# A change to a kernel

A Trainium2 kernel in raw Bass. Each change is traced through the code before it is run; then its result is given, and at the end why.

## The inputs

From the reference program:

~~~python
D_MODEL = 1024
BATCH = 1
SEQ = 256
DEPTH = 2
N_EVEN = (DEPTH + 1) // 2
N_ODD = DEPTH // 2
D_FF = 2816
NORM_EPS = 1e-6
ATTN_HEADS = 8
HEAD_DIM = 64
ATTN_WIDTH = ATTN_HEADS * HEAD_DIM
ROT_DIM = HEAD_DIM // 4
ROPE_THETA = 500000.0
MOBA_BLOCK = 256
MOBA_TOPK = 3
MOBA_Q_CHUNK = 32
LRU_WIDTH = 512
LRU_HEADS = 8
LRU_HEAD_DIM = LRU_WIDTH // LRU_HEADS
LRU_CONV = 4
LRU_C = 8.0
AB_IN = 3 * ATTN_WIDTH + 2 * LRU_WIDTH
AB_OUT = ATTN_WIDTH + LRU_WIDTH
SC_WIDTH = D_MODEL
SC_CONV = 3
DEPTH_2 = 1
GRID_W = 64
CTX_LEN = 256
MIX_WIDTH = D_MODEL
FOURIER_HEAD_DIM = 64
FOURIER_WIDTH = MIX_WIDTH // 4
FOURIER_HEADS = FOURIER_WIDTH // FOURIER_HEAD_DIM
SSD_WIDTH = MIX_WIDTH - FOURIER_WIDTH
SSD_HEAD_DIM = 64
SSD_HEADS = SSD_WIDTH // SSD_HEAD_DIM
SSD_GROUPS = 4
SSD_STATE = 128
GROUP_STATE = SSD_GROUPS * SSD_STATE
CONV_WIDTH = 3
CHUNK = 128
N_MOD = 9
MACARON_WEIGHT = 0.5
EPS = 1e-6
CONV_DIM = GROUP_STATE + SSD_WIDTH + GROUP_STATE
_drawn_inputs = setup_inputs
def setup_inputs(seed=0):
    out = dict(first_inputs(seed))
    for name, value in second_inputs(seed + 1).items():
        if name != "x":
            out[name + "_2"] = value
    return out
def setup_inputs(seed=0):
    import zlib
    import numpy as np
    out = dict(_drawn_inputs(seed))
    spreads = {}
    factors = {'lru_gate_a_b': 27.893,
     'lru_gate_x_b': 8.0,
     'ctx_2': 35.912,
     'ada_b_2': 3.429,
     'ffn1_norm_pre_2': 2.83,
     'ffn1_norm_post_2': 3.506,
     'conv_b_2': 8.0,
     'd_skip_2': 30.123,
     'ffn2_norm_pre_2': 3.141,
     'ffn2_norm_post_2': 3.976,
     'c_ctx_2': 4.283}
    for name, (base, spread) in spreads.items():
        noise = np.random.default_rng([zlib.crc32(name.encode()), seed]).standard_normal(out[name].shape)
        drawn = base * np.exp(spread * noise) if base else spread * noise
        out[name] = jnp.asarray(drawn.astype(out[name].dtype))
    for name, factor in factors.items():
        out[name] = (out[name] * factor).astype(out[name].dtype)
    return out
~~~

## The kernel

This version passes the check below. Parts that the changes do not touch are left out, as marked.

~~~python
from contextlib import ExitStack
import numpy as np
import concourse.bass as bass
from concourse import mybir
F32 = mybir.dt.float32
F32R = mybir.dt.float32r
ACT = mybir.ActivationFunctionType
ALU = mybir.AluOpType
AX = mybir.AxisListType
P = 128
D = 1024
KT = D // P
# ... lines 13 to 19 stand in the diff
HEADS, HD = 8, 64
HALF_ROT = HD // 8
LRU_W = 512
LT = LRU_W // P
LRU_CONV = 4
LRU_C = 8.0
SC_CONV = 3
# ... lines 27 to 29 left out
GW = SSD_W // SSD_G
HPG = SSD_H // SSD_G
FOURIER = 256
XBC_T = (512 + SSD_W + 512) // P
CM_T, XS_T, BM_T = 0, 4, 10
NDT = 2 * SSD_H
N_MOD = 9
EPS = 1e-6
# ... lines 38 to 46 stand in the diff
for _name, _n in PHASES:
    BASE[_name] = NSLOT
    NSLOT += _n
SUB = [name for name, _ in PHASES]
FFNS = [s for s, name in enumerate(SUB) if "ffn" in name]
# ... lines 52 to 57 left out
EARLY = [s for s in range(1, len(SUB)) if SOURCE[s] != s - 1]
READY = [s for s in EARLY if s in FFNS and s - 1 in FFNS]
LEFT = {s: 2 if s in WITH_POST else 0 for s in range(len(SUB))}
NORMS = [("pre", 0, t) for t in range(TT)]
for _s in range(len(SUB)):
# ... lines 63 to 67 left out
for _s in range(len(SUB)):
# ... lines 69 to 72 left out
X_NEW_N = {s: 2 * TT * (i + 1) for i, s in enumerate(WITH_POST)}
FIRST_N = {}
# ... lines 75 to 85 stand in the diff
        def sem(name):
            return stack.enter_context(nc.semaphore(name))
        raw = sb("raw", [P, RING, SLOT])
        w_hi = sb("w_hi", [P, RING, SLOT], F32R)
        w_lo = sb("w_lo", [P, RING, SLOT], F32R)
        hT_hi = sb("hT_hi", [P, KT, TOK], F32R)
        hT_lo = sb("hT_lo", [P, KT, TOK], F32R)
        actT_hi = sb("actT_hi", [P, 2, TOK], F32R)
        actT_lo = sb("actT_lo", [P, 2, TOK], F32R)
# ... lines 95 to 99 left out
        shift_row = sb("shift_row", [P, D])
        post_row = sb("post_row", [P, D])
        mod_row = sb("mod_row", [P, D])
# ... lines 103 to 107 left out
        arena = sb("arena", [P, 13580])
        ident = sb("ident", [P, P])
        lru_cols = sb("lru_cols", [P, LT, 8])
        rope = sb("rope", [P, TT, 2, HALF_ROT])
        sc_cols = sb("sc_cols", [P, KT, SC_CONV])
        ssd_cols = sb("ssd_cols", [P, XBC_T, 4])
        ssd_rows = sb("ssd_rows", [P, 2 * NDT + SSD_H])
        ssd_norm = sb("ssd_norm", [P, SSD_W])
        tri = sb("tri", [P, 2, TT, TOK])
# ... lines 117 to 125 stand in the diff
        neg_a = sb("neg_a", [P, NDT])
# ... lines 127 to 131 left out
        gu = stack.enter_context(nc.psum_tensor("gu", [P, TT, 512], F32))
        tp = stack.enter_context(nc.psum_tensor("tp", [P, TT, 512], F32))
        def part(at, *shape):
            n = int(np.prod(shape))
            v = arena[:, at:at + n]
            if len(shape) == 2:
                v = v.rearrange("p (a b) -> p a b", a=shape[0])
# ... lines 139 to 148 stand in the diff
        gelu = part(2060, LT, TOK)
# ... lines 150 to 161 left out
        causal = mod_row[:, 0:3 * P]
        lru_tmp = mod_row[:, 384:416].rearrange("p (q i) -> p q i", q=8)
        soft = mod_row[:, 416:480].rearrange("p (q h t) -> p q h t", q=4, h=HEADS)
        gate_bd = shift_row[:].rearrange("p (g i c) -> p g i c", g=2, i=LT)
# ... lines 166 to 184 left out
        landed = [sem(f"landed_{r}") for r in range(RING)]
        hi_ready, lo_ready, slot_used = sem("hi_ready"), sem("lo_ready"), sem("slot_used")
        consts, late_consts, c_loaded, ctx_loaded, x_loaded, stored = sem("consts"), sem("late_consts"), sem("c_loaded"), sem("ctx_loaded"), sem("x_loaded"), sem("stored")
        row_pre, row_post, pre_mod, post_mod = sem("row_pre"), sem("row_post"), sem("pre_mod"), sem("post_mod")
        halves = sem("halves")
        ssq_ready, rstd_ready, x_new, xn_ready = sem("ssq_ready"), sem("rstd_ready"), sem("x_new"), sem("xn_ready")
        hT_psum, hT_hi_ready, hT_lo_ready = sem("hT_psum"), sem("hT_hi_ready"), sem("hT_lo_ready")
        first_tok = sem("first_tok")
# ... lines 193 to 200 stand in the diff
        lru_tanh, lru_decay, lru_ratio, lru_root, rec_ready = sem("lru_tanh"), sem("lru_decay"), sem("lru_ratio"), sem("lru_root"), sem("rec_ready")
        roped, qkT_psum, qkT_hi, qkT_lo = sem("roped"), sem("qkT_psum"), sem("qkT_hi"), sem("qkT_lo")
        scores_done, masked_ready, exp_ready = sem("scores_done"), sem("masked_ready"), sem("exp_ready")
        expT_psum, expT_ready, attn_psum, attn_ready = sem("expT_psum"), sem("expT_ready"), sem("attn_psum"), sem("attn_ready")
        sc_gate, sc_mixed = sem("sc_gate"), sem("sc_mixed")
        dt_z, dt_exp, dta_ready, a_exp = sem("dt_z"), sem("dt_exp"), sem("dta_ready"), sem("a_exp")
        p_psum, p_ready, p_arg, p_exp = sem("p_psum"), sem("p_ready"), sem("p_arg"), sem("p_exp")
        pads, xbc_evac, conv_done, xbc_ready = sem("pads"), sem("xbc_evac"), sem("conv_done"), sem("xbc_ready")
        tokT_psum, tok_ready, xdt_ready = sem("tokT_psum"), sem("tok_ready"), sem("xdt_ready")
        state_psum, state_ready, wide_ready = sem("state_psum"), sem("state_ready"), sem("wide_ready")
        four_psum, four_ready = sem("four_psum"), sem("four_ready")
        yoff_psum, yoff_used, cb_psum, cb_ready = sem("yoff_psum"), sem("yoff_used"), sem("cb_psum"), sem("cb_ready")
# ... lines 213 to 219 stand in the diff
            return ctx_x if s in CTX else x
        def dn_bank(b):
# ... lines 222 to 229 stand in the diff
            return dn_bank(p % 4) if turn else any_bank([4, 5, 0, 1, 2][p])
        def in_bank(s, t, half):
            return gu[:, half, :] if t and SUB[s] in APART else tp[:, half, :]
        def half_of(half):
            return slice(half * D // 2, (half + 1) * D // 2)
        x_cols = dn[:, :, :].rearrange("p t d -> p (t d)")
# ... lines 236 to 252 stand in the diff
            sp.wait_ge(stored, 16 * TT)
        def slot_landed(eng, n, it=0):
            eng.wait_ge(landed[n % RING], 16 * (n // RING + 1) + 16 * it)
        @block.tensor
        def _(pe):
            def transposed(s, t):
                if t and SUB[s] not in APART:
                    pe.wait_ge(hT_lo_ready, 2 * (TT * s + t))
                for half in range(2):
                    pe.wait_ge(xn_ready, 2 * (TT * s + t) + half + 1)
                    for q in range(4):
                        k = 4 * half + q
                        m = pe.transpose(in_bank(s, t, half)[:, q * P:(q + 1) * P], xn[:, t, k * P:(k + 1) * P], ident[:])
                    m.then_inc(hT_psum, 1)
# ... lines 267 to 291 left out
            def down_slot(n, a_hi, a_lo, k, tiles, start, stop, it=0, used=True):
                pe.wait_ge(lo_ready, n + 1 + RING * it)
                r = n % RING
                for t in tiles:
                    for half in range(2):
                        c = slice(512 * half, 512 * (half + 1))
                        for q, (a, w) in enumerate(((a_hi, w_hi), (a_lo, w_hi), (a_hi, w_lo))):
                            m = pe.matmul(dn[:, t, c], a[:, k, t * P:(t + 1) * P], w[:, r, c],
                                          start=start and q == 0, stop=stop and q == 2)
                        if stop and (half == 0 or not used):
                            m.then_inc(first_tok, 1)
                if used:
                    m.then_inc(slot_used, 1)
            def out_proj(n, order, parts, first=True):
# ... lines 306 to 308 left out
                for t in range(TT):
# ... lines 310 to 327 stand in the diff
            def first_slots(s, n0, between=None):
# ... lines 329 to 343 left out
            def ffn(s, n0):
                c0 = FFNS.index(s) * STEPS
                end = LAST[s] - 2
                def act_transposed(c, it=0, bank=tp[:, 0, :]):
                    pe.wait_ge(act_ready, TT * (c + 1) + TT * it)
                    for t in range(TT):
                        for kk in range(2):
                            m = pe.transpose(bank[:, kk * TOK + t * P:kk * TOK + (t + 1) * P],
                                             act_tok[:, t, kk * P:(kk + 1) * P], ident[:])
                    m.then_inc(actT_psum, 1)
                def gate_up(n, r=0):
                    for si in range(4):
                        wide_slot(n + si, si, range(TT), gu, it=r)
                def down(n, c, first=False, r=0, it=0):
# ... lines 358 to 415 stand in the diff
                down_slot(end + 1, a_hi, a_lo, 1, [0], False, True, used=False)
# ... lines 417 to 420 left out
            def ab(s, n0):
# ... lines 422 to 578 left out
            def ssd(s, n0):
# ... lines 580 to 662 left out
                out_proj(n0 + 25, range(2, KT), [MIX0["ssd"] + MIX_SSD] * KT, first=False)
# ... lines 664 to 671 stand in the diff
        def _(act):
            def copy(o, i, done, **kw):
                act.activation(o, i, ACT.Copy, **kw).then_inc(done, 1)
# ... lines 675 to 681 left out
            def after_slots(n, count, it=0):
                for q in range(count):
                    upper(n + q + RING, it)
# ... lines 685 to 695 left out
            def in_squares(s, tiles=range(TT)):
                for t in tiles:
                    for half in range(2):
                        if SOURCE[s] is not None:
                            act.wait_ge(x_new, X_NEW_N[SOURCE[s]] - 2 * TT + 2 * t + half + 1)
                        else:
                            act.wait_ge(ctx_loaded if s in CTX else x_loaded, 16)
                        c = half_of(half)
                        act.activation(xn[:, t, c], stream_of(s)[:, t, c], ACT.Square, scale=1.0 / D ** 0.5,
                                       accum_out=ssq[:, t, half:half + 1]).then_inc(ssq_ready, 1)
            def in_upper(s, tiles=range(TT)):
                for t in tiles:
                    for half in range(2):
# ... lines 709 to 719 stand in the diff
                    act.wait_ge(actT_psum, c + 1 + it)
                    copy(o[:, 0:2, :], bank.rearrange("p (k c) -> p k c", k=2), actT_hi_ready)
                def gate(t):
                    act.activation(silu[:, t, :], gu[:, t, 0:FS], ACT.Silu).then_inc(silu_ready, 1)
                def gates(n, r=0):
                    act.wait_ge(slot_used, n + 4 + RING * r)
                    gate(0)
                    gate(1)
                def step(j, it=0):
# ... lines 729 to 739 left out
                    elif j == STEPS - 1:
                        after_slots(n + 3, 2)
                        act_upper(c0 + STEPS - 1, o=last_act(s)[0])
# ... lines 743 to 765 stand in the diff
                else:
# ... lines 767 to 769 left out
                    act.wait_ge(slot_used, n0 + 4)
                    gate(1)
                after_slots(n0 + 3, 1)
# ... lines 773 to 793 stand in the diff
                    for i in range(LT):
                        act.activation(o[:, i, :], dn[:, g, i * TOK:(i + 1) * TOK], ACT.Sigmoid,
                                       bias=lru_cols[:, i, 5 + g:6 + g]).then_inc(gates_ready, 1)
# ... lines 797 to 802 left out
            def ab(s, n0):
                act.wait_ge(late_consts, ALL_LATE)
                act.wait_ge(lam_z, 1)
                act.activation(lru_tmp[:, 1, :], lru_tmp[:, 1, :], ACT.Exp).then_inc(lam_exp, 1)
                after_slots(n0, 4)
# ... lines 808 to 814 stand in the diff
                    copy(lx[:, 2 * pair:2 * pair + 2, LRU_CONV - 1:],
                         dn[:, 0, pair * 512:(pair + 1) * 512].rearrange("p (i c) -> p i c", i=2), ab_evac)
                for pair in range(2):
                    after_slots(n0 + 8 + 2 * pair, 2)
                    act.wait_ge(slot_used, n0 + 8 + 2 * pair + 2)
# ... lines 820 to 924 left out
            def ssd(s, n0):
# ... lines 926 to 969 left out
                for t in range(TT):
# ... lines 971 to 974 left out
# ... lines 975 to 984 stand in the diff
# ... lines 985 to 1003 left out
        def _(dve):
            steps = [0]
            def then(ins):
                steps[0] += 1
                ins.then_inc(dve_step, 1)
                dve.wait_ge(dve_step, steps[0])
# ... lines 1010 to 1016 left out
            def after_slots(n, count, it=0):
                for q in range(count):
                    rest(n + q + RING, it)
# ... lines 1020 to 1048 left out
            def normalised(s, tiles=range(TT)):
                for t in tiles:
                    dve.wait_ge(rstd_ready, NORM_N["pre", s, t])
                    if s in MOD:
                        dve.wait_ge(pre_mod, PRE_MOD_N[s])
                    else:
                        dve.wait_ge(row_pre, PRE_DMA_N[s])
                    for half in range(2):
                        c = half_of(half)
                        m = dve.scalar_tensor_tensor(xn[:, t, c], stream_of(s)[:, t, c], rstd[:, t:t + 1], pre_row[:, c],
                                                     ALU.mult, ALU.mult)
                        if s in MOD:
                            then(m)
                            m = dve.tensor_tensor(xn[:, t, c], xn[:, t, c], shift_row[:, c], ALU.add)
                        m.then_inc(xn_ready, 1)
# ... lines 1064 to 1069 left out
            def log1p(tiles):
# ... lines 1071 to 1075 left out
                then(dve.tensor_scalar(acc, s2, 1.0 / 17, None, ALU.mult))
# ... lines 1077 to 1095 stand in the diff
                    dve.wait_ge(actT_hi_ready, c + 1 + it)
                    lower(o[1][:, 0:2, :], bank.rearrange("p (k c) -> p k c", k=2), o[0][:, 0:2, :], actT_lo_ready)
# ... lines 1098 to 1100 left out
                def gates(c, it=0):
                    gated(c, 0, it)
# ... lines 1103 to 1111 stand in the diff
                        act_lower(c0 + STEPS - 1, bank=gu[:, 0, :])
                        in_lower(s + 1, [1])
                    elif j == STEPS - 1:
                        after_slots(n + 3, 2)
                        act_lower(c0 + STEPS - 1, o=last_act(s))
# ... lines 1117 to 1139 stand in the diff
                    after_slots(n0 + 2, 2)
# ... lines 1141 to 1145 left out
                if s == TAIL:
                    dve.wait_ge(p_exp, 1)
                    then(dve.tensor_tensor(exp_p[:, :, :], exp_p[:, :, :], dt[:, :, :], ALU.mult))
# ... lines 1149 to 1169 stand in the diff
                then(dve.tensor_scalar(lru_tmp[:, 0, :], lam, -1.0, None, ALU.mult))
# ... lines 1171 to 1174 left out
                then(dve.scalar_tensor_tensor(lru_tmp[:, 5, :], lru_tmp[:, 4, :], 2.0, lru_tmp[:, 5, :], ALU.mult, ALU.add))
# ... lines 1176 to 1182 stand in the diff
                for j in range(LRU_CONV):
# ... lines 1184 to 1333 left out
            def ssd(s, n0):
# ... lines 1335 to 1397 left out
                for t in range(TT):
# ... lines 1399 to 1401 left out
                    dve.wait_ge(mix_hi, MIX0["ssd"] + 3 + 2 * t)
# ... lines 1403 to 1411 stand in the diff
            rest(2)
# ... lines 1413 to 1431 left out
        def _(pool):
            steps = [0]
            def then(ins):
                steps[0] += 1
                ins.then_inc(pool_step, 1)
                pool.wait_ge(pool_step, steps[0])
            def inverse_root(kind, s, t):
                eps = EPS / 0.25 if kind == "post" and s in FFNS else EPS
                c = slice(t + (2 if kind == "post" else 0), t + (2 if kind == "post" else 0) + 1)
                pool.wait_ge(ssq_ready, 2 * NORM_N[kind, s, t] - 1)
                pool.tensor_scalar(ms[:, c], ssq[:, c, 0], eps, None, ALU.add).then_inc(pool_step, 1)
                pool.wait_ge(ssq_ready, 2 * NORM_N[kind, s, t])
                steps[0] += 1
                pool.wait_ge(pool_step, steps[0])
# ... lines 1446 to 1458 stand in the diff
                    pool.wait_ge(pre_mod, PRE_MOD_N[s])
            def rows_out(s):
# ... lines 1461 to 1481 stand in the diff
            for s, name in enumerate(SUB):
                if s in EARLY and s - 1 in WITH_POST:
                    pool.wait_ge(x_new, X_NEW_N[s - 1])
                if s in WITH_POST:
# ... lines 1486 to 1506 stand in the diff
                    for t in range(TT):
# ... lines 1508 to 1511 left out
                if s in WITH_POST:
                    for t in range(TT):
# ... lines 1514 to 1522 stand in the diff
    return w.reshape(KT, P, -1, P).transpose(2, 1, 0, 3).reshape(-1, SLOT)
# ... lines 1524 to 1527 left out
def swiglu_slots(w_gate, w_up, w_down):
    slots = []
    for j in range(STEPS):
        c = slice(j * FS, (j + 1) * FS)
        slots.append(wide(np.concatenate([w_gate[:, c], w_up[:, c]], axis=1)))
        if j:
            slots.append(w_down[(j - 1) * FS:j * FS])
    slots.append(w_down[(STEPS - 1) * FS:])
    return slots
def mixed_columns(w, which):
    return np.concatenate([columns(w[:, c:c + P]) for c in which])
def kernel(x, ffn1_w_gate, ffn1_w_up, ffn1_w_down, ffn2_w_gate, ffn2_w_up, ffn2_w_down, norm_pre,
# ... lines 1540 to 1544 left out
           ffn2_w_gate_2, ffn2_w_up_2, ffn2_w_down_2):
# ... lines 1546 to 1561 stand in the diff
        "ctx_ffn": first,
# ... lines 1563 to 1571 left out
    stream = np.concatenate([w for name, _ in PHASES for w in phases[name]])
# ... lines 1573 to 1579 left out
    pre, post = (np.stack([norms[name][q] for name in SUB]) for q in range(2))
# ... lines 1581 to 1586 left out
    def tiles(v):
        return np.moveaxis(v.reshape(*v.shape[:-1], -1, P), (-1, -2), (0, 1))
    lru_cols = np.concatenate([tiles(lru_conv_w[0])] + [tiles(v.reshape(1, LRU_W)) for v in
                              (lru_conv_b[0], lru_gate_a_b[0], lru_gate_x_b[0], lru_lambda[0])], axis=2)
# ... lines 1591 to 1596 left out
    by_tile = lambda m: m.reshape(TT, P, TOK).transpose(1, 0, 2)
    small_arrays = {
# ... lines 1599 to 1603 left out
        "sc_cols": tiles(c_conv_w[0]),
        "ssd_cols": np.concatenate([tiles(conv_w_2[0]), tiles(conv_b_2)], axis=2),
        "tri": np.stack([by_tile(pos[:, None] <= pos[None, :]), by_tile(pos[:, None] >= pos[None, :])], axis=1),
# ... lines 1607 to 1627 stand in the diff
    return results.results[0]["out"].reshape(1, TOK, D)
~~~

## The check

Each version is built for the chip and then run in the instruction-level simulator with its race detector on. The run must end, and the outputs must be finite and agree with the reference within bounds. A version can fail by a data race, a semaphore race, a deadlock, NaN or inf, wrong values, a read of memory that it has not written, or a refusal by the build. The simulator fills memory that was never written with NaN and refuses most reads of bytes that still belong to an earlier tile. The race detector takes semaphore waits and drains, with what follows from them, as order. Queue order serves between TensorE's matmuls and transposes, except in the row-tile case below; on another engine it does not order a compute instruction's write after an earlier compute instruction's read, whatever the distance. It also counts as data races, when nothing orders them, two engines on one PSUM bank and 32-partition quadrant, reads included; two matmuls from different row tiles of one tiling mode into one bank and quadrant; and two Pool instructions in which different Q7 cores both read or both write the same 16 partitions, the cores being counted from each operand's start partition. A wait on an engine's compute instruction covers its earlier compute instructions. Most reads of SBUF or PSUM bytes last written under another tensor's name are refused, padding included.

## Change 1, to the kernel above

~~~diff
--- before.py
+++ after.py
@@ -13,7 +13,6 @@
 TOK = 256
 TT = TOK // P
 WARM = 18
-LOW = 32
 FF = 2816
 FS = 256
 STEPS = FF // FS
@@ -38,9 +37,11 @@
 SLOT = 1024
 RING = 6
 SLOTS_FFN = 6 * STEPS
-ADA_CH = N_MOD * D // 512
-ADA_FIRST = 3
-PHASES = [("ffn_0", SLOTS_FFN + 4 * ADA_CH), ("ab", 28), ("ffn_1", SLOTS_FFN),
+ADA_N = N_MOD * D // P
+ADA_Q = D // P
+ADA_RING = 2
+ADA_GROUP = ADA_N // 3
+PHASES = [("ffn_0", SLOTS_FFN), ("ab", 28), ("ffn_1", SLOTS_FFN),
           ("ctx_ffn", SLOTS_FFN), ("ffn_2", SLOTS_FFN), ("sc", 32), ("ctx_mix", 11), ("ffn_3", SLOTS_FFN),
           ("ffn_4", SLOTS_FFN), ("ssd", 31), ("ffn_5", SLOTS_FFN)]
 BASE, NSLOT = {}, 0
@@ -75,11 +76,17 @@
 for _s in range(len(SUB)):
     for _k in (["gu"] if _s in FFNS and _s not in READY else []) + (["dn"] if _s in WITH_POST else []):
         FIRST_N[_k, _s] = max(FIRST_N.values(), default=0) + (1 if _k == "gu" else 3)
+ADA_IN = {}
+for _s in FFNS[:4]:
+    for _j in range(2 if _s == 0 else 1, STEPS):
+        _done = sum(len(v) for v in ADA_IN.values())
+        ADA_IN[_s, _j] = list(range(_done, min(_done + 2, ADA_N)))
+ADA_TURN = {(FFNS[1], 6): 0, (FFNS[2], 8): 1, (FFNS[3], 9): 2}
 LAST = [BASE[name] + dict(PHASES)[name] for name in SUB]
 APART = ("sc", "ctx_mix")
 MIX_AB, MIX_SC, MIX_SSD = 3, 2, 5
 MIX0 = {"ab": 0, "sc": MIX_AB, "ssd": MIX_AB + MIX_SC}
-def build(nc, weights, x_in, ctx_in, pre_rows, post_rows, small, mod, out):
+def build(nc, weights, ada_w, x_in, ctx_in, pre_rows, post_rows, small, mod, out):
     with ExitStack() as stack:
         def sb(name, shape, dt=F32):
             return stack.enter_context(nc.sbuf_tensor(name, shape, dt))
@@ -117,9 +124,8 @@
         dft_l = sb("dft_l", [P, 2, TT, TOK])
         dft_d = sb("dft_d", [P, 2, P])
         fourier_bd = sb("fourier_bd", [P, 2, P])
-        c_cols = sb("c_cols", [P, 2, KT])
-        silu_c = sb("silu_c", [P, 2, KT])
-        c_split = sb("c_split", [P, KT, 64], F32R)
+        mod_cols = sb("mod_cols", [P, ADA_N, 2])
+        ada_bias = sb("ada_bias", [2 * ADA_GROUP, 3, P])
         dt_tmp = sb("dt_tmp", [P, 6, TT * NDT])
         dt = sb("dt", [P, TT, NDT])
         dta = sb("dta", [P, TT, NDT])
@@ -139,10 +145,10 @@
             elif len(shape) == 3:
                 v = v.rearrange("p (a b c) -> p a b c", a=shape[0], b=shape[1])
             return v
-        mod_bias = arena[0:2, 0:N_MOD * D]
-        mod_sum = arena[0:2, N_MOD * D:N_MOD * D + 1536]
-        mod_out = arena[0:2, N_MOD * D + 1536:N_MOD * D + 3072]
-        mod_low = mod_row[0:2, 480:992]
+        ada_raw = part(0, ADA_RING, D)
+        ada_out = part(2 * D, 2, D)
+        c_row = part(8204, 2, D)
+        mod_t = dt_tmp[0:2 * ADA_GROUP, :, :].rearrange("p a b -> p (a b)")[:, 0:P]
         ctx_x = arena[:, 11532:11532 + TT * D].rearrange("p (t d) -> p t d", t=TT)
         lx = part(0, LT, TOK + LRU_CONV - 1)
         xc = part(1036, LT, TOK)
@@ -193,8 +199,9 @@
         silu_ready, act_ready = sem("silu_ready"), sem("act_ready")
         actT_psum, actT_hi_ready, actT_lo_ready = sem("actT_psum"), sem("actT_hi_ready"), sem("actT_lo_ready")
         dve_step, pool_step = sem("dve_step"), sem("pool_step")
-        c_ready, c_split_ready = sem("c_ready"), sem("c_split_ready")
-        ada_low, ada_out, ada_biased, ada_stored = sem("ada_low"), sem("ada_out"), sem("ada_biased"), sem("ada_stored")
+        c_ready = sem("c_ready")
+        ada_landed = [sem(f"ada_landed_{q}") for q in range(ADA_RING)]
+        ada_used, mod_turned, mod_biased, ada_stored = sem("ada_used"), sem("mod_turned"), sem("mod_biased"), sem("ada_stored")
         mixT_psum, mix_hi, mix_lo = sem("mixT_psum"), sem("mix_hi"), sem("mix_lo")
         ab_evac, xc_ready, gates_done, gates_ready = sem("ab_evac"), sem("xc_ready"), sem("gates_done"), sem("gates_ready")
         lam_z, lam_exp, lru_c_ready = sem("lam_z"), sem("lam_exp"), sem("lru_c_ready")
@@ -213,7 +220,7 @@
         rows_psum, arg_ready, dec_ready, g_ready = sem("rows_psum"), sem("arg_ready"), sem("dec_ready"), sem("g_ready")
         row_split_hi, row_split, y_taken, y_gated = sem("row_split_hi"), sem("row_split"), sem("y_taken"), sem("y_gated")
         y_psum, gsq_ready, gr_ready, y_ready = sem("y_psum"), sem("gsq_ready"), sem("gr_ready"), sem("y_ready")
-        late_tiles = {"ada_b": mod_bias, "lru_cols": lru_cols, "rope": rope, "causal": causal, "sc_cols": sc_cols, "ssd_cols": ssd_cols,
+        late_tiles = {"ada_b": ada_bias, "lru_cols": lru_cols, "rope": rope, "causal": causal, "sc_cols": sc_cols, "ssd_cols": ssd_cols,
                       "tri": tri, "dft_l": dft_l, "dft_d": dft_d, "fourier_bd": fourier_bd, "gate_bd": gate_bd}
         ALL_LATE = 16 * (len(late_tiles) + 2)
         def stream_of(s):
@@ -222,8 +229,6 @@
             return dn[:, b // 2, (b % 2) * 512:(b % 2) * 512 + 512]
         def any_bank(b):
             return dn_bank(b) if b < 4 else gu[:, b - 4, :] if b < 6 else tp[:, b - 6, :]
-        def ada_bank(m):
-            return dn_bank(m) if m < ADA_FIRST else tp[:, 1, :]
         def last_act(s):
             return (actT_hi, actT_lo) if s == 0 or s + 1 in READY else (hT_hi, hT_lo)
         def xbc_bank(turn, p):
@@ -236,17 +241,29 @@
         block = stack.enter_context(nc.Block())
         @block.sync
         def _(sp):
-            def load(n_first, r, it):
-                n = n_first + r
+            def load(n):
+                if n >= NSLOT:
+                    return
                 if n >= RING:
-                    sp.wait_ge(lo_ready, n - RING + 1 + RING * it)
-                sp.dma_start(raw[:, r, :], weights[bass.ts(n + RING * it, P), :]).then_inc(landed[r], 16)
+                    sp.wait_ge(lo_ready, n - RING + 1)
+                sp.dma_start(raw[:, n % RING, :], weights[bass.ts(n, P), :]).then_inc(landed[n % RING], 16)
+            def ada_load(i):
+                if i == len(sum([ADA_IN[k] for k in ADA_IN if k[0] == 0], [])):
+                    sp.wait_ge(rec_ready, 1)
+                if i >= ADA_RING:
+                    sp.wait_ge(ada_used, i - ADA_RING + 1)
+                sp.dma_start(ada_raw[:, i % ADA_RING, :], ada_w[bass.ts(i, P), :]).then_inc(ada_landed[i % ADA_RING], 16)
             sp.dma_start(x[:], x_in.rearrange("(t p) d -> p t d", p=P)).then_inc(x_loaded, 16)
-            for r in range(RING):
-                load(0, r, 0)
-            with sp.Fori(0, NSLOT // RING - 1) as it:
-                for r in range(RING):
-                    load(RING, r, it)
+            for n in range(RING):
+                load(n)
+            for s, name in enumerate(SUB):
+                for n in range(BASE[name], LAST[s]):
+                    load(n + RING)
+                    at = n - BASE[name] - 4
+                    if s in FFNS and at % 6 in (1, 4):
+                        slots = ADA_IN.get((s, at // 6 + 1), [])
+                        if at % 6 // 3 < len(slots):
+                            ada_load(slots[at % 6 // 3])
             for t in range(TT):
                 sp.wait_ge(x_new, X_NEW_N[len(SUB) - 1] - 2 * TT + 2 * t + 2)
                 sp.dma_start(out[t * P:(t + 1) * P, :], x[:, t, :]).then_inc(stored, 16)
@@ -310,18 +327,6 @@
                     for i, k in enumerate(order[-2:]):
                         pe.wait_ge(mix_lo, parts[k])
                         down_slot(n + len(order) - 2 + i, hT_hi, hT_lo, k, [t], False, i == 1, used=t == 1)
-            def ada_chunk(n, m, it=0, r=0):
-                if m >= ADA_FIRST:
-                    pe.wait_ge(ada_out, m + ADA_FIRST * it)
-                for si in range(4):
-                    pe.wait_ge(lo_ready, n + si + 1 + RING * r)
-                    for kk in range(2):
-                        k = 2 * si + kk
-                        for q, w in enumerate((w_hi, w_lo)):
-                            mm = pe.matmul(ada_bank(m)[0:64, :], c_split[:, k, :],
-                                           w[:, (n + si) % RING, kk * 512:(kk + 1) * 512],
-                                           start=k == 0 and q == 0, stop=k == KT - 1 and q == 1)
-                    mm.then_inc(slot_used, 1)
             def keep_warm(count, o=tp[:, 1, :]):
                 for _ in range(count):
                     pe.matmul(o, hT_hi[:, 2, 0:P], hT_hi[:, 2:4, :].rearrange("p k c -> p (k c)")[:, 0:o.shape[1]], start=True, stop=True)
@@ -358,58 +363,44 @@
                     pe.wait_ge(actT_lo_ready, c + 1 + it)
                     for kk in range(2):
                         down_slot(n + kk, actT_hi, actT_lo, kk, range(TT), first and kk == 0, False, it=r)
+                def mod_transposed(group):
+                    pe.wait_ge(ada_used, ADA_GROUP * (group + 1))
+                    cols = mod_cols[:, ADA_GROUP * group:ADA_GROUP * (group + 1), :].rearrange("p i v -> p (i v)")
+                    pe.transpose(tp[0:2 * ADA_GROUP, 1, 0:P], cols, ident[:]).then_inc(mod_turned, 1)
                 def step(j, it=0):
                     n = n0 + 4 + 6 * (j - 1)
                     act_transposed(c0 + j - 1, it)
                     gate_up(n, it)
+                    if (s, j) in ADA_TURN:
+                        mod_transposed(ADA_TURN[s, j])
                     if j == 1:
                         if s == TAIL:
                             context_states()
                         if s in EARLY:
                             pe.wait_ge(x_new, X_NEW_N[max(WITH_POST[:WITH_POST.index(s)])])
                     down(n + 4, c0 + j - 1, j == 1, it, it)
-                def steps_with_ada(n, j, m, first=False, it=0):
-                    r, i2 = 4 * it, 2 * it
-                    gate_up(n, r)
-                    ada_chunk(n + 4, m, it, r)
-                    down(n + 8, c0 + j - 1, first, r, i2)
-                    act_transposed(c0 + j, i2)
-                    gate_up(n + 10, r)
-                    ada_chunk(n + 14, m + 1, it, r)
-                    down(n + 18, c0 + j, False, r, i2)
-                    act_transposed(c0 + j + 1, i2)
-                    ada_chunk(n + 20, m + 2, it, r)
                 if s in READY:
                     gate_up(n0)
                 else:
                     first_slots(s, n0, context_x_tokens if s == TAIL else None)
                     if s == TAIL:
                         context_b_tokens()
-                if s == 0:
-                    pe.wait_ge(c_split_ready, 1)
-                    for m in range(ADA_FIRST):
-                        if m == ADA_FIRST - 1:
-                            act_transposed(c0)
-                        ada_chunk(n0 + 4 + 4 * m, m)
-                    steps_with_ada(n0 + 16, 1, ADA_FIRST, first=True)
-                    with pe.Fori(0, STEPS // 2 - 1) as it:
-                        steps_with_ada(n0 + 40, 3, 2 * ADA_FIRST, it=it)
+                for j in range(1, STEPS - 1):
+                    step(j)
+                act_transposed(c0 + STEPS - 2)
+                gate_up(end - 6)
+                pe.wait_ge(actT_lo_ready, c0 + STEPS - 1)
+                if any(k[0] == s for k in ADA_TURN):
+                    pe.wait_ge(mod_biased, 1 + max(g for k, g in ADA_TURN.items() if k[0] == s))
+                if s + 1 in READY:
+                    transposed(s + 1, 0)
+                    down(end - 2, c0 + STEPS - 2)
+                    act_transposed(c0 + STEPS - 1, bank=gu[:, 0, :])
+                    transposed(s + 1, 1)
                 else:
-                    step(1)
-                    with pe.Fori(0, STEPS - 3) as it:
-                        step(2, it)
-                    act_transposed(c0 + STEPS - 2)
-                    gate_up(end - 6)
-                    pe.wait_ge(actT_lo_ready, c0 + STEPS - 1)
-                    if s + 1 in READY:
-                        transposed(s + 1, 0)
-                        down(end - 2, c0 + STEPS - 2)
-                        act_transposed(c0 + STEPS - 1, bank=gu[:, 0, :])
-                        transposed(s + 1, 1)
-                    else:
-                        down_slot(end - 2, actT_hi, actT_lo, 0, range(TT), False, False)
-                        act_transposed(c0 + STEPS - 1)
-                        down_slot(end - 1, actT_hi, actT_lo, 1, range(TT), False, False)
+                    down_slot(end - 2, actT_hi, actT_lo, 0, range(TT), False, False)
+                    act_transposed(c0 + STEPS - 1)
+                    down_slot(end - 1, actT_hi, actT_lo, 1, range(TT), False, False)
                 pe.wait_ge(actT_lo_ready, c0 + STEPS)
                 a_hi, a_lo = last_act(s)
                 down_slot(end, a_hi, a_lo, 0, [0], False, False, used=False)
@@ -664,8 +655,6 @@
             pe.wait_ge(consts, 16)
             for s, name in enumerate(SUB):
                 if s and s not in EARLY:
-                    if s == 1:
-                        pe.wait_ge(ada_out, ADA_CH)
                     keep_warm(WARM)
                 {"ctx_mix": ctx_mix, "ab": ab, "sc": sc, "ssd": ssd}.get(name, ffn)(s, BASE[name])
         @block.scalar
@@ -709,11 +698,6 @@
                         act.wait_ge(hT_psum, 2 * (TT * s + t) + half + 1)
                         copy(hT_hi[:, 4 * half:4 * half + 4, t * P:(t + 1) * P],
                              in_bank(s, t, half).rearrange("p (k c) -> p k c", k=4), hT_hi_ready)
-            def ada_lower(n, m, r=0):
-                act.wait_ge(slot_used, n + RING * r)
-                if 0 < m < ADA_FIRST:
-                    act.wait_ge(ada_out, m)
-                copy(mod_low, ada_bank(m)[LOW:LOW + 2, :], ada_low)
             def ffn(s, n0):
                 c0 = FFNS.index(s) * STEPS
                 def act_upper(c, it=0, o=actT_hi, bank=tp[:, 0, :]):
@@ -743,23 +727,6 @@
                         after_slots(n + 5, 1)
                     else:
                         after_slots(n + 3, 3, it)
-                def steps_with_ada(n, j, it=0):
-                    r, i2 = 4 * it, 2 * it
-                    after_slots(n, 3, r)
-                    gates(n, r)
-                    after_slots(n + 3, 4, r)
-                    ada_lower(n + 8, ADA_FIRST, r)
-                    after_slots(n + 7, 3, r)
-                    act_upper(c0 + j, i2)
-                    after_slots(n + 10, 3, r)
-                    gates(n + 10, r)
-                    after_slots(n + 13, 4, r)
-                    ada_lower(n + 18, ADA_FIRST, r)
-                    after_slots(n + 17, 3, r)
-                    act_upper(c0 + j + 1, i2)
-                    after_slots(n + 20, 3, r)
-                    ada_lower(n + 24, ADA_FIRST, r)
-                    after_slots(n + 23, 1, r)
                 if s in READY:
                     after_slots(n0, 3)
                     gates(n0)
@@ -773,21 +740,13 @@
                 if s == TAIL:
                     context_b_tokens()
                 if s == 0:
-                    for m in range(ADA_FIRST):
-                        if m == ADA_FIRST - 1:
-                            act_upper(c0)
-                        after_slots(n0 + 4 + 4 * m, 4)
-                        ada_lower(n0 + 8 + 4 * m, m)
-                    steps_with_ada(n0 + 16, 1)
-                    with act.Fori(0, STEPS // 2 - 1) as it:
-                        steps_with_ada(n0 + 40, 3, it)
-                else:
-                    step(1)
-                    with act.Fori(0, STEPS - 3) as it:
-                        step(2, it)
-                    if s + 1 in READY:
-                        in_squares(s + 1)
-                    step(STEPS - 1)
+                    act.wait_ge(c_loaded, 32)
+                    act.activation(c_row[:, :, :], c_row[:, :, :], ACT.Silu).then_inc(c_ready, 1)
+                for j in range(1, STEPS - 1):
+                    step(j)
+                if s + 1 in READY:
+                    in_squares(s + 1)
+                step(STEPS - 1)
             def lru_gates():
                 for g, o in enumerate((rgate, igate)):
                     act.wait_ge(gates_done, g + 1)
@@ -808,7 +767,7 @@
                 act.wait_ge(slot_used, n0 + 4)
                 for t in range(TT):
                     copy(qk[:, t, 0:HEADS, :], gu[:, t, :].rearrange("p (h d) -> p h d", h=HEADS), ab_evac, scale=HD ** -0.5)
-                act.wait_ge(ada_stored, 16 * (ADA_CH // ADA_FIRST))
+                act.wait_ge(ada_used, len(sum([ADA_IN[k] for k in ADA_IN if k[0] == 0], [])))
                 for pair in range(2):
                     after_slots(n0 + 4 + 2 * pair, 2)
                     act.wait_ge(slot_used, n0 + 4 + 2 * pair + 2)
@@ -975,10 +934,7 @@
                     copy(hT_hi[:, 6:8, c], gu[:, t, 0:TOK].rearrange("p (k c) -> p k c", k=2), mix_hi)
                 after_slots(n0 + 23, 6)
             act.dma_start(ident[:], small["ident"]).then_inc(consts, 16)
-            act.dma_start(c_cols[:], small["c_cols"]).then_inc(c_loaded, 16)
             in_squares(0)
-            act.wait_ge(c_loaded, 16)
-            act.activation(silu_c[:], c_cols[:], ACT.Silu).then_inc(c_ready, 1)
             upper(0)
             in_upper(0, [0])
             upper(1)
@@ -1077,19 +1033,20 @@
                 for k in range(15, 2, -2):
                     then(dve.scalar_tensor_tensor(acc, acc, 1.0 / k, s2, ALU.add, ALU.mult))
                 then(dve.scalar_tensor_tensor(acc, acc, 1.0, s1, ALU.add, ALU.mult))
-            def split_c():
-                dve.wait_ge(c_ready, 1)
-                dve.wait_ge(halves, 2)
-                for v in range(2):
-                    then(dve.tensor_copy(c_split[:, :, v], silu_c[:, v, :]))
-                    m = dve.tensor_tensor(c_split[:, :, LOW + v], silu_c[:, v, :], c_split[:, :, v].bitcast(F32), ALU.subtract)
-                m.then_inc(c_split_ready, 1)
-            def ada_sum(m, group, it=0):
-                dve.wait_ge(ada_low, m + 1 + ADA_FIRST * it)
+            def ada_sums(i):
+                dve.wait_ge(ada_landed[i % ADA_RING], 16 * (i // ADA_RING + 1))
+                if i:
+                    dve.wait_ge(ada_used, i)
+                w = ada_raw[:, i % ADA_RING, :]
+                rows = (0, 1) if i < 5 * ADA_Q else (0,)
+                for v in rows:
+                    m = dve.tensor_tensor_reduce(ada_out[:, v, :], w, c_row[:, v, :], 1.0, 0.0, ALU.mult, ALU.add, mod_cols[:, i, v:v + 1])
+                m.then_inc(ada_used, 1)
+            def mod_rows(group):
+                dve.wait_ge(mod_turned, group + 1)
                 if group:
-                    dve.wait_ge(ada_biased, group + it)
-                at = m % ADA_FIRST * 512
-                dve.tensor_tensor(mod_sum[:, at:at + 512], ada_bank(m)[0:2, :], mod_low, ALU.add).then_inc(ada_out, 1)
+                    dve.wait_ge(ada_stored, 16 * group)
+                dve.tensor_tensor(mod_t, tp[0:2 * ADA_GROUP, 1, 0:P], ada_bias[:, group, :], ALU.add).then_inc(mod_biased, 1)
             def ffn(s, n0):
                 c0 = FFNS.index(s) * STEPS
                 def act_lower(c, it=0, o=(actT_hi, actT_lo), bank=tp[:, 0, :]):
@@ -1103,9 +1060,16 @@
                     gated(c, 1, it)
                 def step(j, it=0):
                     n = n0 + 4 + 6 * (j - 1)
+                    ada = ADA_IN.get((s, j), [])
                     act_lower(c0 + j - 1, it)
+                    if ada:
+                        ada_sums(ada[0])
                     after_slots(n, 3, it)
                     gates(c0 + j, it)
+                    if ada[1:]:
+                        ada_sums(ada[1])
+                    if (s, j) in ADA_TURN:
+                        mod_rows(ADA_TURN[s, j])
                     if j == STEPS - 1 and s + 1 in READY:
                         in_lower(s + 1, [0])
                         after_slots(n + 3, 3)
@@ -1117,23 +1081,6 @@
                         after_slots(n + 5, 1)
                     else:
                         after_slots(n + 3, 3, it)
-                def steps_with_ada(n, j, m, it=0):
-                    r, i2, group = 4 * it, 2 * it, m // ADA_FIRST
-                    after_slots(n, 3, r)
-                    gates(c0 + j, i2)
-                    after_slots(n + 3, 4, r)
-                    ada_sum(m, group, it)
-                    after_slots(n + 7, 3, r)
-                    act_lower(c0 + j, i2)
-                    after_slots(n + 10, 3, r)
-                    gates(c0 + j + 1, i2)
-                    after_slots(n + 13, 4, r)
-                    ada_sum(m + 1, group, it)
-                    after_slots(n + 17, 3, r)
-                    act_lower(c0 + j + 1, i2)
-                    after_slots(n + 20, 3, r)
-                    ada_sum(m + 2, group, it)
-                    after_slots(n + 23, 1, r)
                 if s in READY:
                     after_slots(n0, 2)
                     gates(c0)
@@ -1149,21 +1096,13 @@
                     dve.wait_ge(tok_ready, TT)
                     x_times(exp_p)
                 if s == 0:
-                    for m in range(ADA_FIRST):
-                        if m == ADA_FIRST - 1:
-                            act_lower(c0)
-                        after_slots(n0 + 4 + 4 * m, 4)
-                        ada_sum(m, 0)
-                    steps_with_ada(n0 + 16, 1, ADA_FIRST)
-                    with dve.Fori(0, STEPS // 2 - 1) as it:
-                        steps_with_ada(n0 + 40, 3, 2 * ADA_FIRST, it)
-                else:
-                    step(1)
-                    with dve.Fori(0, STEPS - 3) as it:
-                        step(2, it)
-                    if s + 1 in READY:
-                        normalised(s + 1)
-                    step(STEPS - 1)
+                    dve.wait_ge(c_ready, 1)
+                    dve.memset(mod_cols[:, 5 * ADA_Q:, 1:2], 0.0)
+                for j in range(1, STEPS - 1):
+                    step(j)
+                if s + 1 in READY:
+                    normalised(s + 1)
+                step(STEPS - 1)
             def ab(s, n0):
                 dve.wait_ge(late_consts, ALL_LATE)
                 lam = lru_cols[:, :, 7]
@@ -1176,7 +1115,7 @@
                 dve.tensor_scalar(lru_tmp[:, 6, :], lru_tmp[:, 5, :], LRU_C, None, ALU.mult)
                 dve.tensor_scalar(lru_tmp[:, 7, :], lru_tmp[:, 5, :], -LRU_C, None, ALU.mult).then_inc(lru_c_ready, 1)
                 after_slots(n0, 4)
-                dve.wait_ge(ada_stored, 16 * (ADA_CH // ADA_FIRST))
+                dve.wait_ge(ada_used, len(sum([ADA_IN[k] for k in ADA_IN if k[0] == 0], [])))
                 then(dve.memset(lx[:, :, 0:LRU_CONV - 1], 0.0))
                 after_slots(n0 + 4, 4)
                 dve.wait_ge(ab_evac, 4)
@@ -1403,9 +1342,7 @@
                     lower(hT_lo[:, 6:8, c], gu[:, t, 0:TOK].rearrange("p (k c) -> p k c", k=2), hT_hi[:, 6:8, c], mix_lo)
                 after_slots(n0 + 23, 6)
             dve.memset(neg_half[:], -0.5).then_inc(halves, 1)
-            dve.memset(c_split[:].bitcast(F32), 0.0).then_inc(halves, 1)
             normalised(0)
-            split_c()
             rest(0)
             in_lower(0, [0])
             rest(1)
@@ -1446,13 +1383,15 @@
                 then(pool.tensor_tensor(ms[:, c], ms[:, c], ssq[:, c, 1], ALU.add))
                 pool.tensor_tensor(rstd[:, c], ms[:, c], neg_half[:, 0:1], ALU.pow).then_inc(rstd_ready, 1)
             def mod_vector(v, q):
-                return mod[v, q * D:(q + 1) * D].partition_broadcast(P)
+                return mod[q * ADA_Q:(q + 1) * ADA_Q, v, :].partition_broadcast(P)
+            def by_tile(row):
+                return row[:].rearrange("p (i j) -> p i j", i=ADA_Q)
             def rows_in(s):
                 pool.dma_start(pre_row[:], pre_rows[s, :].partition_broadcast(P)).then_inc(row_pre, 16)
                 if s in MOD:
                     v, shift, scale, _ = MOD[s]
-                    pool.dma_start(shift_row[:], mod_vector(v, shift)).then_inc(row_pre, 16)
-                    pool.dma_start(mod_row[:], mod_vector(v, scale)).then_inc(row_pre, 16)
+                    pool.dma_start(by_tile(shift_row), mod_vector(v, shift)).then_inc(row_pre, 16)
+                    pool.dma_start(by_tile(mod_row), mod_vector(v, scale)).then_inc(row_pre, 16)
                     pool.wait_ge(row_pre, PRE_DMA_N[s])
                     then(pool.tensor_scalar(mod_row[:], mod_row[:], 1.0, None, ALU.add))
                     pool.tensor_tensor(pre_row[:], pre_row[:], mod_row[:], ALU.mult).then_inc(pre_mod, 1)
@@ -1461,21 +1400,16 @@
                 pool.dma_start(post_row[:], post_rows[s, :].partition_broadcast(P)).then_inc(row_post, 16)
                 if s in MOD:
                     v, _, _, gate = MOD[s]
-                    pool.dma_start(mod_row[:], mod_vector(v, gate)).then_inc(row_post, 16)
+                    pool.dma_start(by_tile(mod_row), mod_vector(v, gate)).then_inc(row_post, 16)
                     pool.wait_ge(row_post, POST_DMA_N[s])
                     pool.tensor_tensor(post_row[:], post_row[:], mod_row[:], ALU.mult).then_inc(post_mod, 1)
                     pool.wait_ge(post_mod, POST_MOD_N[s])
             def pre_roots(s):
                 for t in range(TT):
                     inverse_root("pre", s, t)
-            def ada_group(g):
-                pool.wait_ge(ada_out, ADA_FIRST * (g + 1))
-                if g:
-                    pool.wait_ge(ada_stored, 16 * g)
-                cols = slice(g * ADA_FIRST * 512, (g + 1) * ADA_FIRST * 512)
-                pool.tensor_tensor(mod_out, mod_sum, mod_bias[:, cols], ALU.add).then_inc(ada_biased, 1)
-                pool.wait_ge(ada_biased, g + 1)
-                pool.dma_start(mod[:, cols], mod_out).then_inc(ada_stored, 16)
+            def ada_store(g):
+                pool.wait_ge(mod_biased, g + 1)
+                pool.dma_start(mod[g * ADA_GROUP:(g + 1) * ADA_GROUP, :, :].rearrange("i v j -> (i v) j"), mod_t).then_inc(ada_stored, 16)
             pool.wait_ge(halves, 1)
             rows_in(0)
             pre_roots(0)
@@ -1486,21 +1420,24 @@
                     rows_out(s)
                 pool.wait_ge(xn_ready, 2 * TT * (s + 1))
                 if s == 0:
+                    for v in range(2):
+                        pool.dma_start(c_row[:, v, :], small["c_rows"][v, :].partition_broadcast(P)).then_inc(c_loaded, 16)
                     for tile_name, tile in late_tiles.items():
-                        source = small[tile_name]
-                        if tile_name == "ada_b":
-                            source = source[0, :].partition_broadcast(2)
-                        pool.dma_start(tile if tile_name in ("ada_b", "gate_bd", "causal") else tile[:], source).then_inc(late_consts, 16)
+                        pool.dma_start(tile if tile_name in ("gate_bd", "causal") else tile[:], small[tile_name]).then_inc(late_consts, 16)
                     pool.dma_start(ssd_rows[:], small["ssd_rows"][0, :].partition_broadcast(P)).then_inc(late_consts, 16)
                     pool.dma_start(ssd_norm[:], small["ssd_norm"][0, :].partition_broadcast(P)).then_inc(late_consts, 16)
                     pool.wait_ge(late_consts, ALL_LATE)
                     rows_in(1)
-                    for g in range(ADA_CH // ADA_FIRST - 1):
-                        ada_group(g)
                 if s == SOURCE[CTX[0] - 1] + 1:
                     pool.dma_start(ctx_x, ctx_in.rearrange("(t p) d -> p t d", p=P)).then_inc(ctx_loaded, 16)
+                if s == FFNS[1]:
+                    ada_store(0)
+                    pool.wait_ge(ada_stored, 16)
                 if 0 < s < len(SUB) - 1:
                     rows_in(s + 1)
+                    if s in FFNS[2:4]:
+                        ada_store(FFNS.index(s) - 1)
+                        pool.wait_ge(ada_stored, 16 * FFNS.index(s))
                     if s + 1 in EARLY:
                         pre_roots(s + 1)
                 if name == "ssd":
@@ -1514,9 +1451,6 @@
                         inverse_root("post", s, t)
                 if s + 1 < len(SUB) and s + 1 not in EARLY:
                     pre_roots(s + 1)
-                if s == 0:
-                    ada_group(ADA_CH // ADA_FIRST - 1)
-                    pool.wait_ge(ada_stored, 16 * (ADA_CH // ADA_FIRST))
 def wide(w):
     return w.reshape(KT // 2, 2, P, 512).transpose(0, 2, 1, 3).reshape(KT // 2 * P, SLOT)
 def columns(w):
@@ -1546,16 +1480,8 @@
     first = swiglu_slots(ffn1_w_gate_2[0], ffn1_w_up_2[0], ffn1_w_down_2[0])
     w_in, dt_at = w_in_2[0], 4 * 256 + 512 + SSD_W + 512
     ab, c_in = ab_w_in[0], c_w_in[0]
-    ada = [wide(ada_w_2[0][:, 512 * i:512 * (i + 1)]) for i in range(ADA_CH)]
-    zero = swiglu_slots(ffn1_w_gate[0], ffn1_w_up[0], ffn1_w_down[0])
-    among = [zero[0]] + ada[:ADA_FIRST]
-    for i in range(STEPS // 2):
-        a, b, c = ada[ADA_FIRST * (i + 1):ADA_FIRST * (i + 2)]
-        up_a, down_a, up_b, down_b = zero[4 * i + 1:4 * i + 5]
-        among += [up_a, a, down_a, up_b, b, down_b, c]
-    among.append(zero[-1])
     phases = {
-        "ffn_0": among,
+        "ffn_0": swiglu_slots(ffn1_w_gate[0], ffn1_w_up[0], ffn1_w_down[0]),
         "ab": [wide(ab[:, 0:512]), columns(ab[:, 1536:2560]), wide(ab[:, 512:1024]), wide(ab[:, 1024:1536])]
         + [ab_w_out[0][512:], ab_w_out[0][:512]],
         "ffn_1": swiglu_slots(ffn2_w_gate[0], ffn2_w_up[0], ffn2_w_down[0]),
@@ -1607,21 +1533,21 @@
         "dft_l": np.stack([by_tile(np.cos(turn_l) / 16), by_tile(np.sin(turn_l) / 16)], axis=1),
         "dft_d": np.stack([np.kron(np.eye(2), np.cos(turn_d) / 8), np.kron(np.eye(2), -np.sin(turn_d) / 8)], axis=1),
         "fourier_bd": pairs(fourier_w_2[0]),
-        "c_cols": np.concatenate([tiles(c_2), tiles(c_ctx_2[None, :])], axis=2).transpose(0, 2, 1),
+        "c_rows": np.concatenate([c_2, c_ctx_2[None, :]]),
         "ssd_rows": np.concatenate([dt_bias_2.reshape(1, NDT), a_log_2.reshape(1, NDT), d_skip_2.reshape(1, SSD_H)], axis=1),
         "ssd_norm": ssd_norm_2,
-        "ada_b": ada_b_2,
+        "ada_b": np.repeat(ada_b_2[0].reshape(3, ADA_GROUP, 1, P), 2, axis=2).reshape(3, 2 * ADA_GROUP, P).transpose(1, 0, 2),
     }
     import concourse.bacc as bacc
     from concourse.bass_utils import run_bass_kernel_spmd
     nc = bacc.Bacc("TRN2", target_bir_lowering=False, num_devices=1)
-    arrays = {"weights": stream, "x_in": x[0], "ctx_in": ctx_2[0], "pre_rows": pre, "post_rows": post}
+    arrays = {"weights": stream, "ada_w": ada_w_2[0].T, "x_in": x[0], "ctx_in": ctx_2[0], "pre_rows": pre, "post_rows": post}
     arrays.update(small_arrays)
     arrays = {name: np.ascontiguousarray(v, dtype=np.float32) for name, v in arrays.items()}
     aps = {name: nc.dram_tensor("in_" + name, v.shape, F32, kind="ExternalInput").ap() for name, v in arrays.items()}
-    mod = nc.dram_tensor("mod", [2, N_MOD * D], F32, kind="Internal").ap()
+    mod = nc.dram_tensor("mod", [ADA_N, 2, P], F32, kind="Internal").ap()
     out = nc.dram_tensor("out", [TOK, D], F32, kind="ExternalOutput").ap()
-    build(nc, aps["weights"], aps["x_in"], aps["ctx_in"], aps["pre_rows"], aps["post_rows"],
+    build(nc, aps["weights"], aps["ada_w"], aps["x_in"], aps["ctx_in"], aps["pre_rows"], aps["post_rows"],
           {name: aps[name] for name in small_arrays}, mod, out)
     nc.compile()
     results = run_bass_kernel_spmd(nc, [{"in_" + name: v for name, v in arrays.items()}], core_ids=[0])
~~~

### Trace

**Step 1. Hunks in order.**
- Constants: `LOW`, `ADA_CH`, `ADA_FIRST` go. `ADA_N`=72, `ADA_Q`=8, `ADA_RING`=2 and `ADA_GROUP`=24 come, and `ffn_0` shrinks to `SLOTS_FFN`=66 slots.
- `ADA_IN` and `ADA_TURN` schedule the work over four FFNs.
- Tiles: `c_cols`, `silu_c`, `c_split` are replaced by `mod_cols`, `ada_bias`. Arena views `ada_raw` (0 to 2048), `ada_out` (2048 to 4096), `c_row` (8204 to 10252). `mod_t` lies in `dt_tmp`.
- Semaphores: `ada_landed[2]`, `ada_used`, `mod_turned`, `mod_biased`.
- SP: unrolled loads plus `ada_load`.
- PE: `ada_chunk` removed, `mod_transposed` into `tp` bank 1. All FFNs, `s == 0` included, share one step loop and one ending.
- ACT and DVE: the `steps_with_ada` bodies are removed. `s == 0` runs `step(1..10)`. DVE gains `ada_sums` and `mod_rows`.
- Pool: `c_row` loads, `ada_store`, tiled `mod` reads.
- Host: `ada_w` transposed, `c_rows`, repeated bias, `mod` as [72, 2, 128].

**Step 2. Schedule counts.** `FFNS` begins 0, 2, 3, 4. For s=0, j=2..10 gives 18 items (0 to 17). For s=2, j=1..10 gives 20 (to 38). For s=3, 20 more (to 58). For s=4, j=1..7 gives the last 14 (to 72). `ADA_TURN` (2,6) needs `ada_used` 24, which is reached at j=3. (3,8) needs 48, reached at j=5. (4,9) needs 72, reached at j=7. All waits are met beforehand.

**Step 3. Ring of `ada_raw`.** Item i waits `ada_used >= i - 1` before overwriting half `i % 2`. DVE waits `16 * (i // 2 + 1)` on that half's own semaphore. Trips 0, 1, 2: item 2 waits for `ada_used` 1, which the second reduction of item 0 (v=1) raises, and that covers v=0. `ada_out` rewritten by item i follows `dve.wait_ge(ada_used, i)`. Ordered.

**Step 4. Values.** `ada_w` row i*128+p holds weight column i*128+p, so `mod_cols[p, i, v]` is the dot product with silu(c). The transpose of [128, 48] gives row 2i+v, the repeated bias has the same rows, and `"i v j -> (i v) j"` stores them likewise. Column v=1 for i of 40 and above is set by the memset before `ada_used` rises. The indices agree.

**Step 5. `tp` bank 1.** `mod_transposed` writes `tp[0:48, 1, 0:128]`; `mod_rows` reads it after `mod_turned`. Between them and the next PE write of bank 1, `act_transposed` uses bank 0 by default, `gate_up` uses `gu`, `down` uses `dn`. The ending waits `mod_biased` before `transposed(s + 1, 0)`. Closed by that wait. `mod_t` is rewritten only after `ada_stored` reaches 16 * group.

**Step 6. Pool progress.** At s=2 the queue holds `rows_in(3)` until `ada_stored` 16, which follows step 6 of that FFN. The rows are needed only before step 10, so no cycle appears. At s=3 and s=4 the targets are 32 and 48, matching groups 1 and 2.

**Step 7. Arena across `ab`.** ACT and DVE wait `ada_used` 18 before writing `lx`, so the first items are read by then. `ada_load(18)` waits `rec_ready`, whose increments stand in left-out lines. Whether `ab` uses 8204 to 10252 also cannot be seen. Neither is counted as a fault.

**Step 8. The ending of `ffn_0`.** The old s=0 path ended each `steps_with_ada` with `down(n + 18, ...)` before `act_transposed(c0 + j + 1)`. Both actT halves of the previous chunk were therefore consumed before the transpose signalled the next one. What does the shared ending do for s=0? Here `n0`=0, `end`=64, and s+1=1 is `ab`, not in `READY`, so the else branch runs on PE:
- `down_slot(end - 2, actT_hi, actT_lo, 0, ...)`, slot 62;
- `act_transposed(c0 + STEPS - 1)`, raising `actT_psum` to 11;
- `down_slot(end - 1, actT_hi, actT_lo, 1, ...)`, slot 63, reading `actT_hi[:, 1, :]` and `actT_lo[:, 1, :]`.

ACT in step 10 (n = 0+4+54 = 58) runs `after_slots(n + 3, 2)` and then `act_upper(c0 + STEPS - 1, o=last_act(s)[0])`. The unchanged line `return (actT_hi, actT_lo) if s == 0 or s + 1 in READY else (hT_hi, hT_lo)` gives `actT_hi` for s=0. So ACT writes `actT_hi[:, 0:2, :]`, k=1 included, once `actT_psum` reaches 11.

**Step 9. Does any wait hold that write behind slot 63?** `act_upper` waits only `actT_psum`. `after_slots(61, 2)` calls `upper(67)` and `upper(68)`; at most these need slots 61 and 62 released, since slot n+RING reuses the ring place of n. Slot 63's release belongs to `upper(69)`, reached by the later `after_slots(n + 5, 1)`. `actT_psum` comes from a PE transpose issued before slot 63's matmuls, so it cannot cover them. DVE's `act_lower(c0 + STEPS - 1, o=last_act(s))` similarly writes `actT_lo` after `actT_hi_ready`, with `after_slots(n + 3, 2)` in front, also stopping at 62. The Trainium skill's overview states that engines run in parallel and synchronise only through semaphores. No semaphore orders the slot 63 reads against either write.

**Step 10. Other FFNs for contrast.** With s+1 in `READY`, `down(end - 2, ...)` consumes both slots before `act_transposed`, so actT is free. For the remaining ones the target is hT, whose reads ended with the last `gate_up`. Only s=0 pairs the late read with an actT target.

**Step 11. Weighing.** The unordered ACT write and PE read of `actT_hi[:, 1, :]` at the end of the first FFN exist on every schedule. On timing, slot 63's twelve 512-column matmuls begin right after the transposes, so the copy may also corrupt values, but the race detector should stop first. The left-out `ab` lines and the legality of `tensor_tensor_reduce`, on which the Trainium skill does not say more, are lesser doubts. The forecast is a data race on `actT_hi`, then `actT_lo`.

Verdict before the run: it fails with a data race (chance of passing: 4 in 100).

### Result

The version failed with a data race.

~~~text
RaceCondition: Single-core race (core 0)
WRITE(actT_hi) without proper synchronization with prior op READ(actT_hi) which is PE instruction #822, but this WRITE is only synchronized with PE instructions through #816.
Prior Instruction I-2244 :  PE Matmult out=[dt.float32@dn_set+512:[[2048, 128], [1, 512]]] in=[dt.float32r@w_lo_set+3584:[[6144, 128], [1, 512]], dt.float32r@actT_hi_set+256:[[512, 128], [1, 128]]] start_tensor_calc=False stop_tensor_calc=False tile_size=(128, 128) tile_position=(0, 0) 
Current Instruction I-11019 : ACT Activation wait:S[actT_psum]>=11 out=[dt.float32r@actT_hi_set:[[512, 128], [1, 512]]] in=[dt.float32@tp_set:[[1024, 128], [1, 512]], 0, 1, 0] func=ActivationFunctionType.Copy  update:S[actT_hi_ready]++1
~~~

## Trying a fix

Steps 8 and 9 found this fault: I-11019 is ACT's copy into `actT_hi` after `actT_psum` reaches 11, which covers PE only through #816; I-2244 (#822) is slot 63 reading `actT_hi[:, 1, :]`. The `s == 0` exception in `last_act` no longer fits the shared ending.

~~~diff
--- before.py
+++ after.py
@@ -231,5 +231,5 @@
             return dn_bank(b) if b < 4 else gu[:, b - 4, :] if b < 6 else tp[:, b - 6, :]
         def last_act(s):
-            return (actT_hi, actT_lo) if s == 0 or s + 1 in READY else (hT_hi, hT_lo)
+            return (actT_hi, actT_lo) if s + 1 in READY else (hT_hi, hT_lo)
         def xbc_bank(turn, p):
             return dn_bank(p % 4) if turn else any_bank([4, 5, 0, 1, 2][p])
~~~

The last chunk of `ffn_0` now goes to `hT_hi` and `hT_lo`. Their gate and up reads precede the transposes that raise `actT_psum` to 11, so that wait covers them; slot 63 keeps both actT tiles. PE, ACT and DVE all follow `last_act`, and no count moves. The main risk is a later fault hidden so far, likely in the arena during `ab`, where `c_row` and `rec_ready` rest on left-out lines. Chance of passing: 76 in 100.

The patched version passed the check.

The pass confirms that the late slot 63 reads no longer meet an unordered write and that no further fault lay behind this one in this check; the patched version was not run on a chip. The patch cures the fault with no added wait and gives up no part of the change. Issuing slot 63 before `act_transposed` for `s == 0` would also put both actT reads ahead of `actT_psum` 11; that was not run. The forecast's arena risk was a guess at left-out lines. The try's claim about the gate and up reads of `hT_hi` and `hT_lo` also rests on a left-out body, that of `wide_slot`; the pass agrees with it.

## Why change 1 failed

Engines are ordered only by semaphores, as the Trainium skill's overview states, and a wait on a PE compute instruction's increment covers earlier PE compute instructions, not later ones. Before the change, `down(n + 18, c0 + j, False, r, i2)` put both actT reads ahead of the next transposes. A chip is exposed too, since ACT can overwrite an operand that a matmul is still to read; whether it does depends on timing.

The trace in hindsight. Steps 8 and 9 decided it: the late slot 63 read, the actT target for `s == 0`, and `actT_psum` 11 coming from transposes issued earlier. Recounted, `ADA_IN` totals 18, 38, 58 and 72, and slot 63 has twelve matmuls.

Step 9's bounds of slot 62 rest on the left-out `upper` for ACT and `rest` for DVE, but the message confirms the missing order for ACT's write. The `actT_lo` write that step 9 names is not in the message; the patch moves that write as well.

The doubts in steps 7 and 11, about the arena during `ab` and about `tensor_tensor_reduce`, did not come true: the patched version keeps those lines and passes this check.

To carry over. When a special case is folded into a shared code path, check each helper that still tests for that case (here `last_act`): every earlier compute instruction's read of the old contents of the buffer it picks must be covered by a wait or an explicit drain of the writer, directly or through other waits.
